# A change to a kernel

A Trainium2 kernel in Tile. Each change is traced through the code before it is run; then its result is given, and at the end why.

## The inputs

From the reference program:

~~~python
D_MODEL = 2048
BATCH = 1
SEQ = 256
DEPTH = 1
CHUNK = 64
Q_BLOCK = 128
NORM_EPS = 1e-6
ROPE_THETA = 10000.0
MASK_VALUE = -1e30
HG_HEADS = 4
HG_DK = 128
HG_DV = 128
HG_WIDTH = HG_HEADS * HG_DV
SB_HEADS = 6
SB_DH = 128
SB_WIDTH = SB_HEADS * SB_DH
MLA_HEADS = 6
MLA_NOPE = 128
MLA_ROPE = 64
MLA_V = 128
MLA_Q_RANK = 512
MLA_KV_RANK = 256
MLA_WIDTH = MLA_HEADS * MLA_V
MIX_WIDTH = HG_WIDTH + SB_WIDTH + MLA_WIDTH
IN_SIZES = (HG_HEADS * HG_DK, HG_HEADS * HG_DK, HG_WIDTH, HG_WIDTH,
            SB_WIDTH, SB_WIDTH, SB_WIDTH, MLA_Q_RANK, MLA_KV_RANK + MLA_ROPE)
IN_COLS = 4 * HG_WIDTH + 3 * SB_WIDTH + MLA_Q_RANK + MLA_KV_RANK + MLA_ROPE
D_FF = ((8 * D_MODEL + 3 * 256 - 1) // (3 * 256)) * 256
kernel_name = 'hybrid_hgrn2_stickbreak_mla_block'
_first_inputs = setup_inputs
_narrow_inputs = setup_inputs
~~~

The reference program's inputs, by name, type and shape:

~~~text
x: float32 [1, 256, 2048]
positions: int32 [1, 256]
attn_norm_g: float32 [1, 2048]
w_in: float32 [1, 2048, 5184]
hg_lower_bounds: float32 [1, 512]
hg_norm_g: float32 [1, 512]
sb_norm_g: float32 [1, 768]
mla_q_norm_g: float32 [1, 512]
mla_w_uq: float32 [1, 512, 1152]
mla_kv_norm_g: float32 [1, 256]
mla_w_ukv: float32 [1, 256, 1536]
mla_out_norm_g: float32 [1, 768]
w_o: float32 [1, 2048, 2048]
ffn_norm_g: float32 [1, 2048]
w_gate: float32 [1, 2048, 5632]
w_up: float32 [1, 2048, 5632]
w_down: float32 [1, 5632, 2048]
final_norm_g: float32 [2048]
~~~

## The kernel

This version passes the check below.

~~~python
import math
from contextlib import ExitStack
import numpy as np
import concourse.bass as bass
import concourse.tile as tile
from concourse import mybir
F32 = mybir.dt.float32
F32R = mybir.dt.float32r
BF16 = mybir.dt.bfloat16
I32 = mybir.dt.int32
AF = mybir.ActivationFunctionType
ALU = mybir.AluOpType
AX = mybir.AxisListType
P = 128
D = 2048
S = 256
DFF = 5632
EPS = 1e-6
LEVELS = (64, 32, 16, 8, 4, 2, 1)
C_HQ, C_HF, C_HI, C_HG = 0, 512, 1024, 1536
C_SQ, C_SK, C_SV, C_CQ, C_CKV = 2048, 2816, 3584, 4352, 4864
G_ATTN, G_FFN, G_HG, G_SB, G_MLA, G_QN, G_KVN, G_END = 0, 16, 32, 36, 42, 48, 52, 54
K_ID, K_T, K_NU, K_NO, K_PM, K_ONE, K_FR, K_END = 0, 128, 256, 384, 512, 640, 641, 642
ROWS = {"w_in": 2048, "w_uq": 512, "w_ukv": 256, "w_o": 2048, "w_gate": 2048, "w_up": 2048, "w_down": 5632}
CUTS = {"w_in": 4 * (512,) + 6 * (384,) + (512, 320), "w_uq": 3 * (384,), "w_ukv": 4 * (384,), "w_o": 4 * (512,),
        "w_gate": 11 * (512,), "w_up": 11 * (512,), "w_down": 4 * (512,)}
def _turn_parts():
    from fractions import Fraction
    two_pi = Fraction("6.28318530717958647692528676655900576839433879875021164194988918461563281257")
    rest, parts = 1 / two_pi, []
    for _ in range(5):
        e = math.floor(math.log2(abs(float(rest))))
        unit = Fraction(2) ** (e - 11)
        part = round(rest / unit) * unit
        parts.append(float(part))
        rest -= part
    return parts
TURN = _turn_parts()
AHEAD = 400
WIDTH = 2
SABBUFS = 3
WARM = 9
MAGIC = 12582912.0
LOGEXP = "natural_log_exp_and_others"
def build(tc, x, xT, pos, gains, fgain, lbraw, w_in, w_uq, w_ukv, w_o, w_gate, w_up, w_down, cst, msk, out, dbg=None):
    nc = tc.nc
    pe, act, dve, pool, sp = nc.tensor, nc.scalar, nc.vector, nc.gpsimd, nc.sync
    dbg = dbg or {}
    es = ExitStack()
    cons = es.enter_context(tc.tile_pool(name="cons", bufs=1))
    slabp = es.enter_context(tc.tile_pool(name="slabp", bufs=4))
    actp = es.enter_context(tc.tile_pool(name="actp", bufs=16))
    resid = es.enter_context(tc.tile_pool(name="resid", bufs=1))
    small = es.enter_context(tc.tile_pool(name="small", bufs=1))
    psA = es.enter_context(tc.tile_pool(name="psA", bufs=4, space=bass.MemoryType.PSUM))
    psM = es.enter_context(tc.tile_pool(name="psM", bufs=4, space=bass.MemoryType.PSUM))
    uid = [0]
    def nm(s):
        uid[0] += 1
        return f"{s}_{uid[0]}"
    def acc_tile():
        return [psA.tile([P, 512], F32, name=nm("acc"), tag="acc") for _ in range(2)]
    def bank():
        return psM.tile([P, 512], F32, name=nm("bank"), tag="bank")
    def act_tile():
        return actp.tile([P, 2, 2, 256], F32R, name=nm("at"), tag="at")
    def sm(n, tag="sm", bufs=24):
        return small.tile([P, n], F32, name=nm(tag), tag=tag, bufs=bufs)
    def tt(o, a, b, op):
        dve.tensor_tensor(o, a, b, op=op)
    def stt(o, a, s, b, op0, op1):
        dve.scalar_tensor_tensor(o, a, s, b, op0=op0, op1=op1)
    def ts(o, a, s1, op0, s2=None, op1=None):
        if op1 is None:
            dve.tensor_scalar(o, a, s1, None, op0=op0)
        else:
            dve.tensor_scalar(o, a, s1, s2, op0=op0, op1=op1)
    ahead = [0]
    def split_w(w, r0, c0, n, pieces=1, between=None):
        raw = slabp.tile([P, 2, 512], F32, name=nm("raw"), tag="raw", bufs=4)
        with tc.high_priority(offset=ahead[0]):
            hi = slabp.tile([P, 2, 512], F32R, name=nm("hi"), tag="hi")
            lo = slabp.tile([P, 2, 512], F32R, name=nm("lo"), tag="lo")
            at = ROWS[w.tensor.name] * c0 + r0 * n
            wv = w[at:at + 2 * P * n].rearrange("(p t c) -> p t c", p=P, t=2)
            for j in range(pieces):
                js = slice(j * 2 // pieces, (j + 1) * 2 // pieces)
                if between and j:
                    between(j)
                sp.dma_start(raw[:, js, :n], wv[:, js, :])
            for j in range(pieces):
                js = slice(j * 2 // pieces, (j + 1) * 2 // pieces)
                act.copy(hi[:, js, :n], raw[:, js, :n])
                tt(lo[:, js, :n], raw[:, js, :n], hi[:, js, :n].bitcast(F32), ALU.subtract)
        return hi, lo
    def gemm_slab(acc, w, r0, c0, n, at, start, stop, pieces=1, between=None):
        gemm_mm(acc, split_w(w, r0, c0, n, pieces, between), n, at, start, stop)
        tick()
    tasks = []
    spawn = tasks.append
    def tick():
        for t in tasks[:WIDTH]:
            if next(t, tasks) is tasks:
                tasks.remove(t)
    def pause(n):
        for _ in range(n):
            yield
    def flush():
        while tasks:
            tick()
    def gemm_mm(acc, hilo, n, at, start, stop, bs=(0, 1), cs=None):
        hi, lo = hilo
        cs = cs or slice(0, n)
        for b in bs:
            for j in range(2):
                o = acc[b][:, cs]
                ah = at[:, 0, j, b * P:(b + 1) * P]
                al = at[:, 1, j, b * P:(b + 1) * P]
                pe.matmul(o, lhsT=ah, rhs=hi[:, j, cs], start=start and j == 0, stop=False)
                pe.matmul(o, lhsT=ah, rhs=lo[:, j, cs], start=False, stop=False)
                pe.matmul(o, lhsT=al, rhs=hi[:, j, cs], start=False, stop=stop and j == 1)
    def split_act(dst, j, src, g):
        act.activation(dst[:, 0, j, :], src, AF.Copy, scale=g)
        stt(dst[:, 1, j, :], src, g, dst[:, 0, j, :].bitcast(F32), ALU.mult, ALU.subtract)
    def ptt(o, a, b, op):
        pool.tensor_tensor(o, a, b, op=op)
    def pts(o, a, s1, op0, s2=None, op1=None):
        if op1 is None:
            pool.tensor_scalar(o, a, s1, None, op0=op0)
        else:
            pool.tensor_scalar(o, a, s1, s2, op0=op0, op1=op1)
    expo = cons.tile([P, 8], F32, name="expo")
    pool.memset(expo, -0.5)
    def rsqrt_mean(ss, n, cols):
        v = sm(cols)
        ts(v, ss, 1.0 / n, ALU.mult, EPS, ALU.add)
        r = sm(cols)
        pool.tensor_tensor(r, v, expo[:, :cols], op=ALU.pow)
        return r
    gcol = cons.tile([P, G_END], F32, name="gcol")
    sp.dma_start(gcol, gains)
    def gc(base, i):
        return gcol[:, base + i:base + i + 1]
    mix = tc.tile_pool(name="mix", bufs=1)
    mp = mix.__enter__()
    def big(tag, shape=(P, 2, 512), dt=F32, bufs=1):
        return mp.tile(list(shape), dt, name=nm(tag), tag=tag, bufs=bufs)
    zeros = big("sab", (P, 512), BF16, bufs=SABBUFS)
    pool.memset(zeros, 0.0)
    idle = bank()
    for _ in range(WARM):
        pe.matmul(idle, lhsT=zeros[:, 0:P], rhs=zeros, start=True, stop=True)
    K = cons.tile([P, K_END], F32, name="cst")
    M = big("msk", (P, len(LEVELS), P), I32)
    xts = []
    r1ps = bank()
    sqs = big("scx", (P, 2, 256))
    def load_x(i):
        raw = big(("L1", "L2", "L3", "L4", "L5", "L6", "L7", "L0")[i], (P, 2, 256))
        at = act_tile()
        xv = xT[i * 65536:(i + 1) * 65536].rearrange("(p t n) -> p t n", p=P, t=2)
        pieces = 2 if i == 0 else 1
        def piece(p):
            js = slice(p * 2 // pieces, (p + 1) * 2 // pieces)
            sp.dma_start(raw[:, js, :], xv[:, js, :])
            for j in range(js.start, js.stop):
                split_act(at, j, raw[:, j, :], gc(G_ATTN, 2 * i + j))
        piece(0)
        xts.append((at, raw))
        return piece
    def sumsq_x(i):
        raw = xts[i][1]
        if i == 0:
            act.activation(sqs, raw, AF.Square)
            return
        sq = big("on", (P, 2, 256), bufs=2)
        act.activation(sq, raw, AF.Square)
        pool.tensor_tensor(sqs, sqs, sq, op=ALU.add)
        if i == 7:
            for b in range(2):
                for j in range(2):
                    pe.matmul(r1ps[:, b:b + 1], lhsT=sqs[:, j, b * P:(b + 1) * P], rhs=K[:, K_ONE:K_ONE + 1],
                              start=(j == 0), stop=(j == 1))
    def proj_in(c0, n, hook=None):
        acc = acc_tile()
        for i in range(8):
            rest = hook(i) if hook else None
            gemm_slab(acc, w_in, i * 256, c0, n, xts[i][0], i == 0, i == 7, 2 if hook else 1, rest)
        return acc
    def transpose4(src, dst=None):
        ps = bank()
        for j, row in enumerate(src):
            for b, s in enumerate(row):
                pe.transpose(ps[:, j * 256 + b * P: j * 256 + (b + 1) * P], s, K[:, K_ID:K_ID + P])
        return ps
    act.preload_act_table_set(LOGEXP)
    lb = big("qk2", (P, 512), bufs=2)
    oml = big("qk2", (P, 512), bufs=2)
    def lower_bounds():
        lt = big("sq", (P, 512), bufs=2)
        sp.dma_start(lb, lbraw.partition_broadcast(P))
        tt(lb, lb, lb, ALU.subtract)
        act.activation(lt, lb, AF.Exp)
        act.activation(lt, lt, AF.Ln)
        tt(lb, lb, lt, ALU.subtract)
        act.activation(lb, lb, AF.Exp)
        tt(lb, lb, lb, ALU.subtract)
        ts(oml, lb, -1.0, ALU.mult, 1.0, ALU.add)
    def first_hook(i):
        piece = load_x(i)
        if i == 6:
            sp.dma_start(K, cst)
        if i >= 1:
            sumsq_x(i - 1)
        if i == 7:
            lower_bounds()
        return piece if i == 0 else None
    acc = proj_in(C_HF, 512, first_hook)
    ahead[0] = AHEAD
    sumsq_x(7)
    ss1 = sm(2)
    act.copy(ss1, r1ps[:, 0:2])
    r1 = rsqrt_mean(ss1, D, 2)
    nr1 = sm(2, "nr1", 1)
    ts(nr1, r1, -1.0, ALU.mult)
    rq1 = sm(2, "rq1", 1)
    ts(rq1, r1, 128.0 ** -0.5, ALU.mult)
    sp.dma_start(M, msk)
    def rt(i):
        return resid.tile([P, 2, 512], F32, name=nm("R"), tag=f"R{i}")
    posi = big("sA", (P, 256), bufs=6).bitcast(I32)
    sp.dma_start(posi, pos.partition_broadcast(P))
    ang = big("sA", (P, 256), bufs=6)
    tc.keep_in_program_order(pool.tensor_copy(ang, posi))
    pts(ang, ang, K[:, K_FR:K_FR + 1], ALU.mult)
    angh = big("spl", (P, 256), F32R, bufs=SABBUFS)
    act.copy(angh, ang)
    angh = angh.bitcast(F32)
    angl = big("spl", (P, 256), bufs=SABBUFS)
    ptt(angl, ang, angh, ALU.subtract)
    fr = big("cs", (P, 2, 256))
    turn = fr[:, 1, :]
    pool.memset(turn, 0.0)
    tmp0 = big("sA", (P, 256), bufs=6)
    tmp1 = big("sA", (P, 256), bufs=6)
    for src, cnt in ((angh, 5), (angl, 4)):
        for k in range(cnt):
            pts(tmp0, src, TURN[k], ALU.mult, MAGIC, ALU.add)
            pts(tmp0, tmp0, -MAGIC, ALU.add)
            pts(tmp1, src, TURN[k], ALU.mult)
            ptt(tmp1, tmp1, tmp0, ALU.subtract)
            ptt(turn, turn, tmp1, ALU.add)
            pts(tmp0, turn, MAGIC, ALU.add, -MAGIC, ALU.add)
            ptt(turn, turn, tmp0, ALU.subtract)
    pts(fr[:, 0, :], turn, 0.25, ALU.add)
    pts(tmp0, fr[:, 0, :], MAGIC, ALU.add, -MAGIC, ALU.add)
    ptt(fr[:, 0, :], fr[:, 0, :], tmp0, ALU.subtract)
    pts(fr, fr, 0.49999994, ALU.min, -0.49999994, ALU.max)
    f = rt(0)
    kn = big("L0")
    for b in range(2):
        act.activation(f[:, b, :], acc[b], AF.Sigmoid, scale=r1[:, b:b + 1])
        act.activation(kn[:, b, :], acc[b], AF.Sigmoid, scale=nr1[:, b:b + 1])
    tc.keep_in_program_order(act.preload_act_table_set(LOGEXP))
    omlb = oml.unsqueeze(1).broadcast_to([P, 2, 512])
    lbb = lb.unsqueeze(1).broadcast_to([P, 2, 512])
    tt(f, f, omlb, ALU.mult)
    tt(f, f, lbb, ALU.add)
    la = rt(1)
    lc = rt(2)
    ts(la, f, 2.0 ** -60, ALU.max)
    act.activation(la, la, AF.Ln)
    ts(lc, f, 2.0 ** 60, ALU.mult, 1.0, ALU.min)
    ts(lc, lc, 2.0 ** -64, ALU.max)
    act.activation(lc, lc, AF.Ln)
    tt(la, la, lc, ALU.add)
    tt(kn, kn, omlb, ALU.mult)
    gT = big("L1", (P, 4, 256))
    kT = big("L2", (P, 4, 256))
    def natural_T(dst, src, hp):
        ps = transpose4([[src[:, b, (2 * hp + j) * P:(2 * hp + j + 1) * P] for b in range(2)] for j in range(2)])
        act.copy(dst[:, 2 * hp:2 * hp + 2, :], ps.rearrange("p (h n) -> p h n", h=2))
    def hg_decay():
        yield from pause(6)
        for hp in range(2):
            ps = bank()
            for j in range(2):
                h = 2 * hp + j
                for b in range(2):
                    pe.matmul(ps[:, j * 256 + b * P: j * 256 + (b + 1) * P], lhsT=la[:, b, h * P:(h + 1) * P],
                              rhs=K[:, K_T:K_T + P], start=True, stop=True)
            act.copy(gT[:, 2 * hp:2 * hp + 2, :], ps.rearrange("p (h n) -> p h n", h=2))
            natural_T(kT, kn, hp)
    spawn(hg_decay())
    acc = proj_in(C_HQ, 512)
    qn = big("L3")
    qT = big("L4", (P, 4, 256))
    for b in range(2):
        act.activation(qn[:, b, :], acc[b], AF.Copy, scale=r1[:, b:b + 1])
    def halves(t, m):
        v = t.rearrange("p h (n two m) -> p (h n) two m", two=2, m=m)
        return v[:, :, 0, :], v[:, :, 1, :]
    sc = big("L5", (P, 8, P))
    S = big("qk2", (P, 4, P), bufs=2)
    scx = big("scx", (P, 4, 128))
    def level_parts(li):
        m = LEVELS[li]
        n = 1024 // (2 * m)
        E = rt(li % 2).rearrange("p a (h n) -> p (a h) n", n=256)
        X = (rt(3) if li == 0 else rt(2) if li % 2 else big("L6")).rearrange("p a (h n) -> p (a h) n", n=256)
        g0, g1 = halves(gT, m)
        e0, e1 = halves(E, m)
        ref = g0[:, :, m - 1:m].broadcast_to([P, n, m])
        tt(e0, ref, g0, ALU.subtract)
        if m == 64:
            act.activation(e0, e0, AF.Exp)
            act.activation(e1, g1, AF.Exp)
        else:
            tt(e1, g1, ref, ALU.subtract)
            act.activation(E, E, AF.Exp)
        k0, _ = halves(kT, m)
        _, q1 = halves(qT, m)
        x0, x1 = halves(X, m)
        tt(x0, e0, k0, ALU.mult)
        tt(x1[:, n // 2:], e1[:, :n // 2], q1[:, :n // 2], ALU.mult)
        tt(x1[:, :n // 2], e1[:, n // 2:], q1[:, n // 2:], ALU.mult)
        return X
    def level_scores(li, X):
        ps = bank()
        W = X.rearrange("p h (b n) -> p (h b) n", b=2)
        for u in range(4):
            pe.matmul(ps[:, u * P:(u + 1) * P], lhsT=W[:, u, :], rhs=W[:, 4 + u, :], start=True, stop=True)
        pv = ps.rearrange("p (u n) -> p u n", u=4)
        if li == 0:
            dve.tensor_copy(S, pv)
        else:
            dve.copy_predicated(S, M[:, li:li + 1, :].broadcast_to([P, 4, P]), pv)
    def settle_scores():
        ps = bank()
        for u in range(4):
            pe.transpose(ps[:, u * P:(u + 1) * P], S[:, u, :], K[:, K_ID:K_ID + P])
        upper = M[:, 0:1, :].broadcast_to([P, 4, P])
        dve.copy_predicated(sc[:, 0:4, :], upper, S)
        dve.copy_predicated(sc[:, 4:8, :], upper, ps.rearrange("p (u n) -> p u n", u=4))
    def cross_parts(X64):
        eg = sm(8, "eg", 1).rearrange("p (h c) -> p h c", c=2)
        act.activation(eg, gT[:, :, 127:192:64], AF.Exp)
        ec = big("ec", (P, 4, 128))
        tt(ec[:, :, 0:64], gT[:, :, 127:128].broadcast_to([P, 4, 64]), gT[:, :, 64:128], ALU.subtract)
        act.activation(ec[:, :, 0:64], ec[:, :, 0:64], AF.Exp)
        act.activation(ec[:, :, 64:128], gT[:, :, 128:192], AF.Exp)
        kc = big("kc", (P, 4, 128))
        qc = big("qc", (P, 4, 128))
        tt(kc[:, :, 0:64], X64[:, :, 0:64], eg[:, :, 0:1].broadcast_to([P, 4, 64]), ALU.mult)
        tt(kc[:, :, 64:128], ec[:, :, 0:64], kT[:, :, 64:128], ALU.mult)
        tt(qc[:, :, 0:64], ec[:, :, 64:128], qT[:, :, 128:192], ALU.mult)
        for o, i in ((0, 2), (2, 0)):
            tt(qc[:, o:o + 2, 64:128], X64[:, i:i + 2, 192:256], eg[:, o:o + 2, 1:2].broadcast_to([P, 2, 64]), ALU.mult)
        return kc, qc
    def hg_scores():
        yield
        for hp in range(2):
            natural_T(qT, qn, hp)
        qk = rt(3)
        tt(qk, qn, kn, ALU.mult)
        dg = sm(8, "dg", 1)
        for b in range(2):
            dve.tensor_reduce(dg.rearrange("p (h b) -> p b h", b=2)[:, b, :], qk[:, b, :].rearrange("p (h k) -> p h k", h=4),
                              axis=AX.X, op=ALU.add)
        tt(sc, K[:, K_ID:K_ID + P].unsqueeze(1).broadcast_to([P, 8, P]),
           dg.unsqueeze(2).broadcast_to([P, 8, P]), ALU.mult)
        X = level_parts(0)
        yield
        kc, qc = cross_parts(X)
        yield
        for li in range(len(LEVELS)):
            nxt = level_parts(li + 1) if li + 1 < len(LEVELS) else None
            if li == 1:
                ps = bank()
                for h in range(4):
                    pe.matmul(ps[:, h * P:(h + 1) * P], lhsT=kc[:, h, :], rhs=qc[:, h, :], start=True, stop=True)
                act.copy(scx, ps.rearrange("p (h n) -> p h n", h=4))
            level_scores(li, X)
            X = nxt
            yield
            if li % 2:
                yield
        settle_scores()
    spawn(hg_scores())
    acc = proj_in(C_HI, 512)
    hv = big("L7")
    for b in range(2):
        act.activation(hv[:, b, :], acc[b], AF.Copy, scale=r1[:, b:b + 1])
    def finish(po, g0, rS=None, gate=None):
        po = po.rearrange("p (b h v) -> p (b h) v", b=2, h=2)
        sq = big("sq", (P, 512), bufs=2).rearrange("p (r v) -> p r v", r=4)
        act.activation(sq, po, AF.Square)
        ss = sm(4)
        dve.tensor_reduce(ss, sq, axis=AX.X, op=ALU.add)
        if rS is not None:
            tt(ss, ss, rS, ALU.mult)
            tt(ss, ss, rS, ALU.mult)
        r = rsqrt_mean(ss, P, 4)
        if rS is not None:
            r2 = sm(4)
            tt(r2, r, rS, ALU.mult)
            r = r2
        on = big("on", (P, 512), bufs=2).rearrange("p (r v) -> p r v", r=4)
        tt(on, po, r.unsqueeze(2).broadcast_to([P, 4, P]), ALU.mult)
        if gate is not None:
            tt(on.rearrange("p (b h) v -> p b h v", b=2), on.rearrange("p (b h) v -> p b h v", b=2),
               gate.rearrange("p b (h v) -> p b h v", h=2), ALU.mult)
        return on
    mixT = {}
    def deliver(on, k, g0):
        ps = transpose4([[on[:, 2 * b + h, :] for b in range(2)] for h in range(2)])
        at = act_tile()
        for h in range(2):
            split_act(at, h, ps[:, h * 256:(h + 1) * 256], gc(g0, h))
        mixT[k] = at
    acc = proj_in(C_HG, 512)
    flush()
    hg = big("L3")
    for b in range(2):
        act.activation(hg[:, b, :], acc[b], AF.Silu, scale=r1[:, b:b + 1])
    def hg_out(hp):
        po = bank()
        for b in range(2):
            for j in range(2):
                h = 2 * hp + j
                o = po[:, b * 256 + j * P: b * 256 + (j + 1) * P]
                pe.matmul(o, lhsT=sc[:, 2 * h + b, :], rhs=hv[:, b, h * P:(h + 1) * P], start=True, stop=(b == 0))
                if b == 1:
                    pe.matmul(o, lhsT=scx[:, h, :], rhs=hv[:, 0, h * P:(h + 1) * P], start=False, stop=True)
        on = finish(po, G_HG + 2 * hp, gate=hg[:, :, hp * 256:(hp + 1) * 256])
        yield from pause(2 + hp)
        deliver(on, hp, G_HG + 2 * hp)
    spawn(hg_out(0))
    spawn(hg_out(1))
    acc = proj_in(C_CQ, 512)
    cq = big("L0")
    ssq = sm(2)
    for b in range(2):
        act.activation(cq[:, b, :], acc[b], AF.Copy, scale=r1[:, b:b + 1])
        junk = big("sq", (P, 512), bufs=2)
        act.activation(junk, cq[:, b, :], AF.Square, accum_out=ssq[:, b:b + 1])
    rq = rsqrt_mean(ssq, 512, 2)
    for b in range(2):
        ts(cq[:, b, :], cq[:, b, :], rq[:, b:b + 1], ALU.mult)
    cqT = []
    def cq_T():
        yield
        yield
        for i in range(2):
            ps = transpose4([[cq[:, b, (2 * i + j) * P:(2 * i + j + 1) * P] for b in range(2)] for j in range(2)])
            at = act_tile()
            for j in range(2):
                split_act(at, j, ps[:, j * 256:(j + 1) * 256], gc(G_QN, 2 * i + j))
            cqT.append(at)
    spawn(cq_T())
    acc = proj_in(C_CKV, 320)
    flush()
    ckv = rt(3)[:, :, 0:384]
    sskv = sm(2)
    for b in range(2):
        act.activation(ckv[:, b, 0:320], acc[b][:, 0:320], AF.Copy, scale=r1[:, b:b + 1])
        dve.tensor_copy(ckv[:, b, 320:384], ckv[:, b, 256:320])
        junk = big("sq", (P, 512), bufs=2)
        act.activation(junk[:, 0:256], ckv[:, b, 0:256], AF.Square, accum_out=sskv[:, b:b + 1])
    rkv = rsqrt_mean(sskv, 256, 2)
    for b in range(2):
        ts(ckv[:, b, 0:256], ckv[:, b, 0:256], rkv[:, b:b + 1], ALU.mult)
    rope = big("L6", (P, 4, 256))
    tc.keep_in_program_order(act.activation(fr, fr, AF.Sin, scale=6.2831845))
    tc.keep_in_program_order(act.preload_act_table_set(LOGEXP))
    cosb = fr[:, 0:1, :]
    sinb = fr[:, 1:2, :]
    def up_T(w, c0, ats, dst, n):
        hl = [split_w(w, i * 256, c0, n * P) for i in range(len(ats))]
        a = [t.rearrange("p (c n) -> p c n", n=256) for t in acc_tile()]
        last = 2 * len(ats) - 1
        for h in range(n):
            o = a[h // 2][:, h % 2, :]
            ws = slice(h * P, (h + 1) * P)
            for i, at in enumerate(ats):
                hi, lo = hl[i]
                for j in range(2):
                    pe.matmul(o, lhsT=hi[:, j, ws], rhs=at[:, 0, j, :], start=(2 * i + j == 0), stop=False)
                    pe.matmul(o, lhsT=hi[:, j, ws], rhs=at[:, 1, j, :], start=False, stop=False)
                    pe.matmul(o, lhsT=lo[:, j, ws], rhs=at[:, 0, j, :], start=False, stop=(2 * i + j == last))
        act.copy(dst[:, 0:2, :], a[0].rearrange("p c n -> p (c n)"))
        act.copy(dst[:, 2:3, :], a[1][:, 0:1, :])
    nu = big("nu", (P, P), F32R)
    act.copy(nu, K[:, K_NU:K_NU + P])
    sqk = {}
    sbA = {}
    def sb_proj(nme, g):
        c0, r = {"q": (C_SQ, rq1), "k": (C_SK, r1), "v": (C_SV, r1)}[nme]
        a = proj_in(c0 + g * 384, 384)
        t = big(("L0", "L4")[g], (P, 2, 384)) if nme == "v" else rt(2 * g + (nme == "k"))[:, :, 0:384]
        for b in range(2):
            act.activation(t[:, b, :], a[b][:, :384], AF.Copy, scale=r[:, b:b + 1])
        sqk[nme, g] = t
    def select_diag(t):
        v = t.rearrange("p (c n) -> p c n", n=P)[:, 0:3:2, :]
        pool.affine_select(v, v, pattern=[[0, 2], [1, P]], compare_op=ALU.is_gt, fill=0.0, base=0, channel_multiplier=-1)
    def sb_scores(h):
        g, hh = divmod(h, 3)
        cs = slice(hh * P, (hh + 1) * P)
        ps = transpose4([[sqk[nme, g][:, b, cs] for b in range(2)] for nme in "qk"])
        qk2 = big("qk2", (P, 2, 256), bufs=2)
        act.copy(qk2, ps.rearrange("p (a n) -> p a n", a=2))
        yield
        z = bank()
        pe.matmul(z[:, 0:256], lhsT=qk2[:, 1, 0:P], rhs=qk2[:, 0, :], start=True, stop=False, skip_group_check=True)
        pe.matmul(z[:, 256:384], lhsT=qk2[:, 1, P:256], rhs=qk2[:, 0, P:256], start=False, stop=False, skip_group_check=True)
        ab = big("sab", (P, 384), bufs=SABBUFS)
        act.activation(ab, z[:, 0:384], AF.Abs)
        act.activation(ab, ab, AF.Exp, scale=-1.0)
        act.activation(ab, ab, AF.Ln, bias=1.0)
        spl = big("spl", (P, 384), bufs=SABBUFS)
        stt(spl, z[:, 0:384], 0.0, ab, ALU.max, ALU.add)
        select_diag(spl)
        sph = big("sq", (P, 384), F32R, bufs=2)
        act.copy(sph, spl)
        sl = big("on", (P, 384), F32R, bufs=2)
        tt(sl, spl, sph.bitcast(F32), ALU.subtract)
        yield from pause(3)
        pe.matmul(z[:, 0:384], lhsT=nu, rhs=sph, start=False, stop=False, skip_group_check=True)
        pe.matmul(z[:, 0:384], lhsT=nu, rhs=sl, start=False, stop=False, skip_group_check=True)
        pe.matmul(z[:, 128:256], lhsT=K[:, K_NO:K_NO + P], rhs=spl[:, 256:384], start=False, stop=True, skip_group_check=True)
        A = big("sA", (P, 384), bufs=6)
        act.activation(A, z[:, 0:384], AF.Exp)
        select_diag(A)
        sbA[h] = A
    def sb_out(pair):
        po = bank()
        for b in range(2):
            for j in range(2):
                h = 2 * pair + j
                g, hh = divmod(h, 3)
                v = sqk["v", g]
                A = sbA[h]
                cs = slice(hh * P, (hh + 1) * P)
                o = po[:, b * 256 + j * P: b * 256 + (j + 1) * P]
                pe.matmul(o, lhsT=A[:, b * P:(b + 1) * P], rhs=v[:, 0, cs], start=True, stop=(b == 0))
                if b == 1:
                    pe.matmul(o, lhsT=A[:, 256:384], rhs=v[:, 1, cs], start=False, stop=True)
        on = finish(po, G_SB + 2 * pair)
        yield
        yield
        deliver(on, 2 + pair, G_SB + 2 * pair)
    qnT = [big("L2", (P, 3, 256)), big("L1", (P, 3, 256))]
    knT = [big("L4", (P, 3, 256)), big("L5", (P, 3, 256))]
    mv = [big("L7", (P, 2, 384)), big("L3", (P, 2, 384))]
    ckvT = act_tile()
    def mla_proj():
        yield
        ps = transpose4([[ckv[:, b, j * P:(j + 1) * P] for b in range(2)] for j in range(2)])
        for j in range(2):
            split_act(ckvT, j, ps[:, j * 256:(j + 1) * 256], gc(G_KVN, j))
        ps = transpose4([[ckv[:, b, 256:384] for b in range(2)]])
        act.copy(rope[:, 3, :], ps[:, 0:256])
        up_T(w_uq, 768, cqT, rope[:, 0:3, :], 3)
        yield
        yield
        sw = []
        for i in range(2):
            ps = bank()
            for j in range(2):
                pe.matmul(ps[:, j * 256:(j + 1) * 256], lhsT=K[:, K_PM:K_PM + P], rhs=rope[:, 2 * i + j, :], start=True, stop=True)
            sw.append(ps)
        for i in range(2):
            t = big("sq", (P, 2, 256), bufs=2)
            tt(t, sw[i].rearrange("p (a n) -> p a n", a=2), sinb.broadcast_to([P, 2, 256]), ALU.mult)
            rv = rope[:, 2 * i:2 * i + 2, :]
            tt(rv, rv, cosb.broadcast_to([P, 2, 256]), ALU.mult)
            tt(rv, rv, t, ALU.add)
        for g in range(2):
            yield
            up_T(w_uq, g * 384, cqT, qnT[g], 3)
        for g in range(2):
            yield
            up_T(w_ukv, g * 384, [ckvT], knT[g], 3)
            a = acc_tile()
            gemm_mm(a, split_w(w_ukv, 0, 768 + g * 384, 384), 384, ckvT, True, True)
            for b in range(2):
                act.copy(mv[g][:, b, :], a[b][:, 0:384])
    scale = 192.0 ** -0.5
    def mla_pair(pair):
        S4 = sm(4)
        heads = [(2 * pair + j, *divmod(2 * pair + j, 3)) for j in range(2)]
        pr = []
        for j, (h, g, hh) in enumerate(heads):
            bp = slice(64 * (h % 2), 64 * (h % 2) + 64)
            s = bank()
            for c0, tb, ns in ((0, 0, 128), (128, 1, 256)):
                tsl = slice(tb * P, (tb + 1) * P)
                o = s[:, c0:c0 + ns]
                pe.matmul(o, lhsT=qnT[g][:, hh, tsl], rhs=knT[g][:, hh, 0:ns], start=True, stop=False)
                pe.matmul(o, lhsT=rope[bp, h // 2, tsl], rhs=rope[bp, 3, 0:ns], start=False, stop=True)
            dve.memset(s[0:64, 64:128], -1e30)
            dve.memset(s[0:64, 320:384], -1e30)
            mx = sm(2)
            dve.tensor_reduce(mx[:, 0:1], s[:, 0:128], axis=AX.X, op=ALU.max)
            dve.tensor_reduce(mx[:, 1:2], s[:, 128:384], axis=AX.X, op=ALU.max)
            ts(mx, mx, -scale, ALU.mult)
            p = big("sab", (P, 384), bufs=SABBUFS)
            act.activation(p[:, 0:128], s[:, 0:128], AF.Exp, bias=mx[:, 0:1], scale=scale, accum_out=S4[:, j:j + 1])
            act.activation(p[:, 128:384], s[:, 128:384], AF.Exp, bias=mx[:, 1:2], scale=scale, accum_out=S4[:, 2 + j:3 + j])
            pr.append(p)
        yield
        yield
        pTs = []
        for p in pr:
            ps = bank()
            for i in range(3):
                pe.transpose(ps[:, i * P:(i + 1) * P], p[:, i * P:(i + 1) * P], K[:, K_ID:K_ID + P])
            pT = big("spl", (P, 384), bufs=SABBUFS)
            act.copy(pT, ps[:, 0:384])
            pTs.append(pT)
        yield
        po = bank()
        for j, (h, g, hh) in enumerate(heads):
            pT = pTs[j]
            cs = slice(hh * P, (hh + 1) * P)
            pe.matmul(po[:, j * P:(j + 1) * P], lhsT=pT[:, 0:P], rhs=mv[g][:, 0, cs], start=True, stop=True)
            o = po[:, 256 + j * P:256 + (j + 1) * P]
            pe.matmul(o, lhsT=pT[:, P:256], rhs=mv[g][:, 0, cs], start=True, stop=False)
            pe.matmul(o, lhsT=pT[:, 256:384], rhs=mv[g][:, 1, cs], start=False, stop=True)
        rS = sm(4)
        dve.reciprocal(rS, S4)
        on = finish(po, G_MLA + 2 * pair, rS=rS)
        yield
        yield
        deliver(on, 5 + pair, G_MLA + 2 * pair)
    spawn(mla_proj())
    sb_proj("q", 0)
    sb_proj("k", 0)
    flush()
    for i in range(3):
        spawn(sb_scores(i))
        spawn(mla_pair(i))
    sb_proj("q", 1)
    sb_proj("k", 1)
    for h in range(3, 6):
        spawn(sb_scores(h))
    sb_proj("v", 0)
    flush()
    spawn(sb_out(0))
    sb_proj("v", 1)
    flush()
    spawn(sb_out(1))
    spawn(sb_out(2))
    x2 = []
    for g in range(4):
        t = rt(g)
        sp.dma_start(t, x[:, g * 512:(g + 1) * 512].rearrange("(b p) c -> p b c", p=P))
        x2.append(t)
    x2T = {}
    ss2 = sm(8, "ss2", 1)
    early = (0, 1, 5, 6, 7)
    finalk = (2, 3, 4)
    def wo_part(a, g, ks, first, last):
        for i, k in enumerate(ks):
            gemm_slab(a, w_o, k * 256, g * 512, 512, mixT[k], first and i == 0, last and i == len(ks) - 1)
    accs = [acc_tile(), acc_tile()]
    for g in range(2):
        wo_part(accs[g], g, early, True, False)
    flush()
    if "mixT" in dbg:
        for i in range(8):
            sp.dma_start(dbg["mixT"][i], mixT[i].bitcast(F32))
    mix.__exit__(None, None, None)
    late = es.enter_context(tc.tile_pool(name="late", bufs=2))
    def wo_end(a, g):
        t = x2[g]
        for b in range(2):
            tt(t[:, b, :], t[:, b, :], a[b], ALU.add)
            junk = late.tile([P, 512], F32, name=nm("junk"), tag="junk", bufs=1)
            act.activation(junk, t[:, b, :], AF.Square, accum_out=ss2[:, 2 * g + b:2 * g + b + 1])
        def turn_x2():
            yield
            for i in range(2):
                ps = transpose4([[t[:, b, (2 * i + j) * P:(2 * i + j + 1) * P] for b in range(2)] for j in range(2)])
                at = act_tile()
                for j in range(2):
                    split_act(at, j, ps[:, j * 256:(j + 1) * 256], gc(G_FFN, 4 * g + 2 * i + j))
                x2T[2 * g + i] = at
        spawn(turn_x2())
    for g in range(2):
        wo_part(accs[g], g, finalk, False, True)
        wo_end(accs[g], g)
    for g in range(2, 4):
        a = acc_tile()
        wo_part(a, g, early, True, False)
        wo_part(a, g, finalk, False, True)
        wo_end(a, g)
    if "x2" in dbg:
        for g in range(4):
            sp.dma_start(dbg["x2"][:, g * 512:(g + 1) * 512].rearrange("(b p) c -> p b c", p=P), x2[g])
    ssum = sm(2)
    dve.tensor_reduce(ssum, ss2.rearrange("p (g b) -> p b g", b=2), axis=AX.X, op=ALU.add)
    r2 = rsqrt_mean(ssum, D, 2)
    hid = {}
    def ff(w, c0):
        a = acc_tile()
        for i in range(8):
            gemm_slab(a, w, i * 256, c0, 512, x2T[i], i == 0, i == 7)
        return a
    def turn_hid(g, hh):
        yield
        for i in range(2):
            ps = transpose4([[hh[:, b, (2 * i + j) * P:(2 * i + j + 1) * P] for b in range(2)] for j in range(2)])
            n = 2 * g + i
            at = act_tile() if n < 8 else late.tile([P, 2, 2, 256], F32R, name=nm("ht"), tag="ht", bufs=14)
            pv = ps.rearrange("p (j n) -> p j n", j=2)
            act.copy(at[:, 0, :, :], pv)
            tt(at[:, 1, :, :], pv, at[:, 0, :, :].bitcast(F32), ALU.subtract)
            hid[n] = at
    for g in range(11):
        a = ff(w_gate, g * 512)
        sg = late.tile([P, 2, 512], F32, name=nm("sg"), tag="sg", bufs=1)
        for b in range(2):
            act.activation(sg[:, b, :], a[b], AF.Silu, scale=r2[:, b:b + 1])
        a = ff(w_up, g * 512)
        hh = late.tile([P, 2, 512], F32, name=nm("hh"), tag="hh", bufs=1)
        for b in range(2):
            stt(hh[:, b, :], a[b], r2[:, b:b + 1], sg[:, b, :], ALU.mult, ALU.mult)
        spawn(turn_hid(g, hh))
    gf = late.tile([P, D], F32, name="gf", bufs=1)
    sp.dma_start(gf, fgain.partition_broadcast(P))
    ss3 = sm(10, "ss3", 1)
    def settle(g, b, a, cs, col):
        tb = x2[g][:, b, cs]
        tt(tb, tb, a[b][:, cs], ALU.add)
        junk = late.tile([P, 512], F32, name=nm("junk"), tag="junk", bufs=1)
        act.activation(junk[:, cs], tb, AF.Square, accum_out=ss3[:, 5 * b + col:5 * b + col + 1])
    def finish_rows(b, cols):
        ssum = sm(1)
        dve.tensor_reduce(ssum, ss3[:, 5 * b:5 * b + cols], axis=AX.X, op=ALU.add)
        r3 = rsqrt_mean(ssum, D, 1)
        for k in range(4):
            o = x2[k][:, b, :]
            if k in (0, 2):
                act.activation(o, o, AF.Copy, scale=r3)
            elif k == 3:
                stt(o, o, r3, gf[:, k * 512:], ALU.mult, ALU.mult)
            else:
                ts(o, o, r3, ALU.mult)
            sp.dma_start(out[b * P:(b + 1) * P, k * 512:(k + 1) * 512], o)
    whole, left, right = slice(0, 512), slice(0, 256), slice(256, 512)
    for g in range(4):
        a = acc_tile()
        held = 4 if g == 3 else 0
        for k in range(22 - held):
            gemm_slab(a, w_down, k * 256, g * 512, 512, hid[k], k == 0, k == 21)
        if not held:
            for b in range(2):
                settle(g, b, a, whole, g)
                tb = x2[g][:, b, :]
                tt(tb, tb, gf[:, g * 512:(g + 1) * 512], ALU.mult)
            continue
        hl = [(k, split_w(w_down, k * 256, g * 512, 512)) for k in range(22 - held, 22)]
        for k, w in hl:
            gemm_mm(a, w, 512, hid[k], False, k == 21, (0,))
        settle(g, 0, a, whole, 3)
        finish_rows(0, 4)
        for k, w in hl:
            gemm_mm(a, w, 512, hid[k], False, k == 21, (1,), left)
        settle(g, 1, a, left, 3)
        tr = x2[g][:, 1, right]
        tt(tr, tr, a[1][:, right], ALU.add)
        a = acc_tile()
        for k, w in hl:
            gemm_mm(a, w, 512, hid[k], k == hl[0][0], k == 21, (1,), right)
        settle(g, 1, a, right, 4)
        finish_rows(1, 5)
    es.close()
def _constants():
    i = np.arange(P)
    cst = np.zeros((P, K_END), np.float32)
    cst[:, K_ID:K_ID + P] = np.eye(P)
    cst[:, K_T:K_T + P] = (i[:, None] <= i[None, :]) & (i[:, None] // 64 == i[None, :] // 64)
    cst[:, K_NU:K_NU + P] = -(i[:, None] >= i[None, :]).astype(np.float32)
    cst[:, K_NO:K_NO + P] = -1.0
    for p in range(P):
        if p % 64 < 32:
            cst[p + 32, K_PM + p] = -1.0
        else:
            cst[p - 32, K_PM + p] = 1.0
    cst[:, K_ONE] = 1.0
    cst[:, K_FR] = (10000.0 ** (-np.arange(0, 64, 2) / 64)).astype(np.float32)[i % 32]
    msk = np.zeros((P, len(LEVELS), P), np.int32)
    for li, m in enumerate(LEVELS):
        msk[:, li, :] = (i[:, None] // (2 * m) == i[None, :] // (2 * m)) & (i[:, None] // m != i[None, :] // m)
    msk[:, 0, :] = i[:, None] < i[None, :]
    return cst, msk.reshape(P, -1)
def _slabs(name, w):
    parts, c0 = [], 0
    for n in CUTS[name]:
        parts.append(w[:, c0:c0 + n].reshape(-1, 2, P, n).transpose(0, 2, 1, 3).ravel())
        c0 += n
    return np.concatenate(parts)
def arrays_of(inputs):
    g = lambda n: np.asarray(inputs[n])
    asc = np.ascontiguousarray
    col = lambda n: g(n).reshape(-1, P).T
    gains = np.concatenate([col(n) for n in ("attn_norm_g", "ffn_norm_g", "hg_norm_g", "sb_norm_g", "mla_out_norm_g",
                                             "mla_q_norm_g", "mla_kv_norm_g")], axis=1)
    uq = g("mla_w_uq")[0].reshape(512, 6, 192)
    uq = np.concatenate([uq[:, :, :128].reshape(512, 768), uq[:, :, 128:].reshape(512, 384)], axis=1)
    ukv = g("mla_w_ukv")[0].reshape(256, 6, 2, 128).transpose(0, 2, 1, 3).reshape(256, 1536)
    cst, msk = _constants()
    x = g("x")[0]
    weights = {"w_in": g("w_in")[0], "w_uq": uq, "w_ukv": ukv, "w_o": g("w_o")[0], "w_gate": g("w_gate")[0],
               "w_up": g("w_up")[0], "w_down": g("w_down")[0]}
    return {
        "x": asc(x), "xT": x.T.reshape(8, 2, P, S).transpose(0, 2, 1, 3).ravel(), "pos": asc(g("positions")[0]), "gains": asc(gains), "fgain": asc(g("final_norm_g")),
        "lbraw": asc(g("hg_lower_bounds")[0]), **{n: _slabs(n, w) for n, w in weights.items()}, "cst": cst, "msk": msk,
    }
def kernel(**inputs):
    import concourse.bacc as bacc
    from concourse.bass_utils import run_bass_kernel_spmd
    arrays = arrays_of(inputs)
    nc = bacc.Bacc("TRN2", target_bir_lowering=False, num_devices=1)
    aps = {n: nc.dram_tensor(n, a.shape, mybir.dt.from_np(a.dtype), kind="ExternalInput").ap() for n, a in arrays.items()}
    out = nc.dram_tensor("out_0_dram", (S, D), F32, kind="ExternalOutput").ap()
    with tile.TileContext(nc) as tc:
        build(tc, **aps, out=out)
    r = run_bass_kernel_spmd(nc, [arrays], core_ids=[0])
    return r.results[0]["out_0_dram"].reshape(1, S, D)
~~~

## The check

Each version is built for the chip and then run in the instruction-level simulator with its race detector on. The run must end, and the outputs must be finite and agree with the reference within bounds. A version can fail by a data race, a semaphore race, a deadlock, NaN or inf, wrong values, a read of memory that it has not written, or a refusal by the build. The simulator fills memory that was never written with NaN and refuses most reads of bytes that still belong to an earlier tile. Tile gives a tile its slot at its first write; tiles of one tag take their slots in the order in which the code first writes them, while other ready work may be reordered; a deadlock over slots is found when the kernel is built.

## Change 1, to the kernel above

~~~diff
--- before.py
+++ after.py
@@ -40,6 +40,8 @@
 WIDTH = 2
 SABBUFS = 3
 WARM = 9
+RAWS = 4
+FAST = 4
 MAGIC = 12582912.0
 LOGEXP = "natural_log_exp_and_others"
 def build(tc, x, xT, pos, gains, fgain, lbraw, w_in, w_uq, w_ukv, w_o, w_gate, w_up, w_down, cst, msk, out, dbg=None):
@@ -49,7 +51,7 @@
     es = ExitStack()
     cons = es.enter_context(tc.tile_pool(name="cons", bufs=1))
     slabp = es.enter_context(tc.tile_pool(name="slabp", bufs=4))
-    actp = es.enter_context(tc.tile_pool(name="actp", bufs=16))
+    actp = es.enter_context(tc.tile_pool(name="actp", bufs=18))
     resid = es.enter_context(tc.tile_pool(name="resid", bufs=1))
     small = es.enter_context(tc.tile_pool(name="small", bufs=1))
     psA = es.enter_context(tc.tile_pool(name="psA", bufs=4, space=bass.MemoryType.PSUM))
@@ -77,7 +79,7 @@
             dve.tensor_scalar(o, a, s1, s2, op0=op0, op1=op1)
     ahead = [0]
     def split_w(w, r0, c0, n, pieces=1, between=None):
-        raw = slabp.tile([P, 2, 512], F32, name=nm("raw"), tag="raw", bufs=4)
+        raw = slabp.tile([P, 2, 512], F32, name=nm("raw"), tag="raw", bufs=RAWS)
         with tc.high_priority(offset=ahead[0]):
             hi = slabp.tile([P, 2, 512], F32R, name=nm("hi"), tag="hi")
             lo = slabp.tile([P, 2, 512], F32R, name=nm("lo"), tag="lo")
@@ -672,21 +674,42 @@
         for i in range(8):
             sp.dma_start(dbg["mixT"][i], mixT[i].bitcast(F32))
     mix.__exit__(None, None, None)
-    late = es.enter_context(tc.tile_pool(name="late", bufs=2))
+    dram = es.enter_context(tc.tile_pool(name="dram", bufs=1, space=bass.MemoryType.DRAM))
+    x2kept = []
+    ffp = es.enter_context(tc.tile_pool(name="ffp", bufs=2))
     def wo_end(a, g):
         t = x2[g]
         for b in range(2):
             tt(t[:, b, :], t[:, b, :], a[b], ALU.add)
-            junk = late.tile([P, 512], F32, name=nm("junk"), tag="junk", bufs=1)
+            junk = ffp.tile([P, 512], F32, name=nm("s1"), tag="s1", bufs=1)
             act.activation(junk, t[:, b, :], AF.Square, accum_out=ss2[:, 2 * g + b:2 * g + b + 1])
+        kept = dram.tile([P, 2, 512], F32, name=nm("kept"), tag=f"kept{g}", bufs=1)
+        act.dma_start(kept, t)
+        x2kept.append(kept)
         def turn_x2():
             yield
             for i in range(2):
+                n = 2 * g + i
                 ps = transpose4([[t[:, b, (2 * i + j) * P:(2 * i + j + 1) * P] for b in range(2)] for j in range(2)])
-                at = act_tile()
+                if n >= FAST:
+                    at = act_tile()
+                    for j in range(2):
+                        split_act(at, j, ps[:, j * 256:(j + 1) * 256], gc(G_FFN, 2 * n + j))
+                    x2T[n] = at
+                    continue
+                A = ffp.tile([P, 8, P], F32, name=nm("T"), tag="T")
                 for j in range(2):
-                    split_act(at, j, ps[:, j * 256:(j + 1) * 256], gc(G_FFN, 4 * g + 2 * i + j))
-                x2T[2 * g + i] = at
+                    act.activation(A[:, 2 * j:2 * j + 2, :], ps[:, j * 256:(j + 1) * 256].rearrange("p (b n) -> p b n", b=2),
+                                   AF.Copy, scale=gc(G_FFN, 2 * n + j))
+                tt(A[:, 4, :], A[:, 1, :], A[:, 3, :], ALU.add)
+                tt(A[:, 5, :], A[:, 4, :], A[:, 0, :], ALU.subtract)
+                tt(A[:, 6, :], A[:, 1, :], A[:, 0, :], ALU.subtract)
+                tt(A[:, 7, :], A[:, 2, :], A[:, 5, :], ALU.subtract)
+                ah = actp.tile([P, 8, P], F32R, name=nm("at"), tag="at")
+                al = actp.tile([P, 8, P], F32R, name=nm("at"), tag="at")
+                act.copy(ah, A)
+                tt(al, A, ah.bitcast(F32), ALU.subtract)
+                x2T[n] = (ah, al)
         spawn(turn_x2())
     for g in range(2):
         wo_part(accs[g], g, finalk, False, True)
@@ -702,39 +725,120 @@
     ssum = sm(2)
     dve.tensor_reduce(ssum, ss2.rearrange("p (g b) -> p b g", b=2), axis=AX.X, op=ALU.add)
     r2 = rsqrt_mean(ssum, D, 2)
+    def acc1():
+        return psA.tile([P, 512], F32, name=nm("acc"), tag="acc")
+    def load(w, r0, c0, spare=False):
+        if spare:
+            raw = ffp.tile([P, 2, 512], F32, name=nm("rawb"), tag="rawb", bufs=RAWS)
+        else:
+            raw = slabp.tile([P, 2, 512], F32, name=nm("raw"), tag="raw", bufs=RAWS)
+        at = ROWS[w.tensor.name] * c0 + r0 * 512
+        sp.dma_start(raw, w[at:at + 2 * P * 512].rearrange("(p t c) -> p t c", p=P, t=2))
+        return raw
+    def halve(src, js, hi=None, lo=None):
+        hi = hi or slabp.tile([P, 2, 512], F32R, name=nm("hi"), tag="hi")
+        lo = lo or slabp.tile([P, 2, 512], F32R, name=nm("lo"), tag="lo")
+        act.copy(hi[:, js, :], src[:, js, :])
+        tt(lo[:, js, :], src[:, js, :], hi[:, js, :].bitcast(F32), ALU.subtract)
+        return hi, lo
+    def fast_weights(wa, wb, r0, c0):
+        with tc.high_priority(offset=ahead[0]):
+            ra, rb = load(wa, r0, c0), load(wb, r0, c0, True)
+            T = ffp.tile([P, 4, 512], F32, name=nm("T"), tag="T")
+            ptt(T[:, 0, :], rb[:, 0, :], ra[:, 0, :], ALU.subtract)
+            ptt(T[:, 1, :], rb[:, 0, :], rb[:, 1, :], ALU.subtract)
+            tt(T[:, 2, :], rb[:, 1, :], T[:, 0, :], ALU.subtract)
+            ptt(T[:, 3, :], ra[:, 1, :], T[:, 2, :], ALU.subtract)
+            a = halve(ra, slice(0, 2))
+            b = halve(rb, slice(1, 2))
+            hT = ffp.tile([P, 4, 512], F32R, name=nm("hT"), tag="hT")
+            lT = ffp.tile([P, 4, 512], F32R, name=nm("lT"), tag="lT")
+            for js in (slice(0, 2), slice(2, 4)):
+                halve(T, js, hT, lT)
+        return a, b, (hT, lT)
+    PRODUCTS = (("p1", 0, 0, 0), ("p6", 5, 2, 2), ("p7", 6, 2, 1), ("p5", 4, 2, 0),
+                ("c11", 2, 0, 1), ("c21", 3, 2, 3), ("c12", 7, 1, 1))
+    def fast_unit(accs, ws, forms, start):
+        ah, al = forms
+        for name, f, which, k in PRODUCTS:
+            hi, lo = ws[which]
+            o = accs[name]
+            last = name[0] == "p" and start == "last"
+            pe.matmul(o, lhsT=ah[:, f, :], rhs=hi[:, k, :], start=start is True, stop=False)
+            pe.matmul(o, lhsT=ah[:, f, :], rhs=lo[:, k, :], start=False, stop=False)
+            pe.matmul(o, lhsT=al[:, f, :], rhs=hi[:, k, :], start=False, stop=last)
+    def plain_unit(accs, wa, wb, at, start, stop):
+        for nme, b, (hi, lo) in (("c11", 0, wa), ("c21", 1, wa), ("c12", 0, wb), ("c22", 1, wb)):
+            o = accs[nme]
+            for j in range(2):
+                ah = at[:, 0, j, b * P:(b + 1) * P]
+                al = at[:, 1, j, b * P:(b + 1) * P]
+                pe.matmul(o, lhsT=ah, rhs=hi[:, j, :], start=start and nme == "c22" and j == 0, stop=False)
+                pe.matmul(o, lhsT=ah, rhs=lo[:, j, :], start=False, stop=False)
+                pe.matmul(o, lhsT=al, rhs=hi[:, j, :], start=False, stop=stop and j == 1)
+    def part(tag, bufs=1):
+        return ffp.tile([P, 512], F32, name=nm(tag), tag=tag, bufs=bufs)
+    def turn_hid(g, hs):
+        if g < 6:
+            f = actp.tile([P, 2, 512], F32, name=nm("at"), tag="at")
+        elif g < 10:
+            f = rt(g - 6)
+        else:
+            f = ffp.tile([P, 2, 512], F32, name=nm("hf"), tag="hf", bufs=1)
+        for i in range(2):
+            ps = transpose4([[hs[b][:, (2 * i + j) * P:(2 * i + j + 1) * P] for b in range(2)] for j in range(2)])
+            act.copy(f[:, i, :], ps)
+            hidf[2 * g + i] = f[:, i, :]
+            yield
+    hidf = {}
+    for g in range(11):
+        accs = {}
+        for i in range(FAST):
+            ws = fast_weights(w_gate, w_up, i * 256, g * 512)
+            if not accs:
+                for n in ("p1", "p6", "p7", "p5"):
+                    accs[n] = bank()
+                for n in ("c11", "c21", "c12", "c22"):
+                    accs[n] = acc1()
+            fast_unit(accs, ws, x2T[i], True if i == 0 else "last" if i == FAST - 1 else False)
+        u1, u3, u2, u4 = part("s1"), part("u3"), part("u2", 2), part("v", 2)
+        act.copy(u1, accs["p1"])
+        tt(u2, u1, accs["p6"], ALU.add)
+        tt(u3, u2, accs["p7"], ALU.add)
+        tt(u2, u2, accs["p5"], ALU.add)
+        tt(u4, u3, accs["p5"], ALU.add)
+        for i in range(FAST, 8):
+            with tc.high_priority(offset=ahead[0]):
+                wa = halve(load(w_gate, i * 256, g * 512), slice(0, 2))
+                wb = halve(load(w_up, i * 256, g * 512, True), slice(0, 2))
+            plain_unit(accs, wa, wb, x2T[i], i == FAST, i == 7)
+            if g == 0 and i == FAST:
+                flush()
+            tick()
+        for b, (ug, cg, uu, cu) in enumerate(((u1, "c11", u2, "c12"), (u3, "c21", u4, "c22"))):
+            tt(ug, ug, accs[cg], ALU.add)
+            act.activation(ug, ug, AF.Silu, scale=r2[:, b:b + 1])
+            tt(uu, uu, accs[cu], ALU.add)
+            stt(uu, uu, r2[:, b:b + 1], ug, ALU.mult, ALU.mult)
+        spawn(turn_hid(g, (u2, u4)))
     hid = {}
-    def ff(w, c0):
-        a = acc_tile()
-        for i in range(8):
-            gemm_slab(a, w, i * 256, c0, 512, x2T[i], i == 0, i == 7)
-        return a
-    def turn_hid(g, hh):
-        yield
-        for i in range(2):
-            ps = transpose4([[hh[:, b, (2 * i + j) * P:(2 * i + j + 1) * P] for b in range(2)] for j in range(2)])
-            n = 2 * g + i
-            at = act_tile() if n < 8 else late.tile([P, 2, 2, 256], F32R, name=nm("ht"), tag="ht", bufs=14)
-            pv = ps.rearrange("p (j n) -> p j n", j=2)
-            act.copy(at[:, 0, :, :], pv)
-            tt(at[:, 1, :, :], pv, at[:, 0, :, :].bitcast(F32), ALU.subtract)
-            hid[n] = at
-    for g in range(11):
-        a = ff(w_gate, g * 512)
-        sg = late.tile([P, 2, 512], F32, name=nm("sg"), tag="sg", bufs=1)
-        for b in range(2):
-            act.activation(sg[:, b, :], a[b], AF.Silu, scale=r2[:, b:b + 1])
-        a = ff(w_up, g * 512)
-        hh = late.tile([P, 2, 512], F32, name=nm("hh"), tag="hh", bufs=1)
-        for b in range(2):
-            stt(hh[:, b, :], a[b], r2[:, b:b + 1], sg[:, b, :], ALU.mult, ALU.mult)
-        spawn(turn_hid(g, hh))
-    gf = late.tile([P, D], F32, name="gf", bufs=1)
-    sp.dma_start(gf, fgain.partition_broadcast(P))
+    pairs = []
+    def split_hid(n):
+        if n < 18:
+            at = act_tile()
+        else:
+            if n % 2 == 0:
+                pairs.append(ffp.tile([P, 2, 2, 2, 256], F32R, name=nm("T"), tag="T"))
+            at = pairs[-1][:, n % 2]
+        f = hidf[n].rearrange("p (j n) -> p j n", j=2)
+        act.copy(at[:, 0, :, :], f)
+        tt(at[:, 1, :, :], f, at[:, 0, :, :].bitcast(F32), ALU.subtract)
+        hid[n] = at
     ss3 = sm(10, "ss3", 1)
     def settle(g, b, a, cs, col):
         tb = x2[g][:, b, cs]
         tt(tb, tb, a[b][:, cs], ALU.add)
-        junk = late.tile([P, 512], F32, name=nm("junk"), tag="junk", bufs=1)
+        junk = ffp.tile([P, 512], F32, name=nm("s1"), tag="s1", bufs=1)
         act.activation(junk[:, cs], tb, AF.Square, accum_out=ss3[:, 5 * b + col:5 * b + col + 1])
     def finish_rows(b, cols):
         ssum = sm(1)
@@ -745,21 +849,34 @@
             if k in (0, 2):
                 act.activation(o, o, AF.Copy, scale=r3)
             elif k == 3:
-                stt(o, o, r3, gf[:, k * 512:], ALU.mult, ALU.mult)
+                stt(o, o, r3, gf[k], ALU.mult, ALU.mult)
             else:
                 ts(o, o, r3, ALU.mult)
             sp.dma_start(out[b * P:(b + 1) * P, k * 512:(k + 1) * 512], o)
+    gf = []
     whole, left, right = slice(0, 512), slice(0, 256), slice(256, 512)
     for g in range(4):
         a = acc_tile()
         held = 4 if g == 3 else 0
         for k in range(22 - held):
+            if g == 0:
+                with tc.high_priority(offset=ahead[0]):
+                    split_hid(k)
+                if k in (14, 16, 18, 20):
+                    i = (k - 14) // 2
+                    x2[i] = rt(i)
+                    sp.dma_start(x2[i], x2kept[i])
             gemm_slab(a, w_down, k * 256, g * 512, 512, hid[k], k == 0, k == 21)
+        if g == 0:
+            for i in range(2):
+                t = ffp.tile([P, 2, 512], F32, name=nm("hT"), tag="hT")
+                sp.dma_start(t, fgain[i * 1024:(i + 1) * 1024].partition_broadcast(P))
+                gf += [t[:, 0, :], t[:, 1, :]]
         if not held:
             for b in range(2):
                 settle(g, b, a, whole, g)
                 tb = x2[g][:, b, :]
-                tt(tb, tb, gf[:, g * 512:(g + 1) * 512], ALU.mult)
+                tt(tb, tb, gf[g], ALU.mult)
             continue
         hl = [(k, split_w(w_down, k * 256, g * 512, 512)) for k in range(22 - held, 22)]
         for k, w in hl:
@@ -823,7 +940,7 @@
     import concourse.bacc as bacc
     from concourse.bass_utils import run_bass_kernel_spmd
     arrays = arrays_of(inputs)
-    nc = bacc.Bacc("TRN2", target_bir_lowering=False, num_devices=1)
+    nc = bacc.Bacc("TRN2", target_bir_lowering=False, num_devices=1, dynamic_dma_scratch_size=1024)
     aps = {n: nc.dram_tensor(n, a.shape, mybir.dt.from_np(a.dtype), kind="ExternalInput").ap() for n, a in arrays.items()}
     out = nc.dram_tensor("out_0_dram", (S, D), F32, kind="ExternalOutput").ap()
     with tile.TileContext(nc) as tc:
~~~

### Trace

1. The hunks, in order.
   - Constants `RAWS = 4` and `FAST = 4` are added.
   - `actp` goes from 16 to 18 slots; `raw` takes `bufs=RAWS`, still 4.
   - `late` is replaced by `dram` (tags `kept0..3`) and `ffp` (tags `s1, T, rawb, hT, lT, u3, u2, v, hf`).
   - `wo_end` spills x2 to DRAM. `turn_x2` writes eight-block forms for n<4.
   - The feed-forward becomes seven products per 2x2 block step for i<4 and plain products for i=4..7. It uses four `bank` and four `acc` PSUM tiles.
   - `turn_hid` stores unsplit hidden tiles in `at`, `R0..3` and `hf`; `split_hid` splits them in the first w_down pass.
   - x2 is reloaded at k=14,16,18,20, and `gf` becomes four half-tiles under `hT`.
   - `dynamic_dma_scratch_size=1024` is passed to `Bacc`.

2. Does SBUF still fit? Bytes per partition:
   - Kept pools: cons 32+224+2592=2848; slabp 12x4096=49152; actp 18x4096=73728; resid 16384; small 24x32+5x32+64=992.
   - ffp: s1 2048, T 16384, rawb 16384, hT 16384, lT 16384, u3 2048, u2 4096, v 4096, hf 4096, which is 81920.
   - The sum is 225024. The Trainium skill gives 224 KiB active on trn2, or 229376, less the descriptor scratch. With the scratch at 1024 the limit is about 228,200, so about 3,200 bytes remain.
   - With the default 16 KiB the sum would not fit, so the `Bacc` argument carries it. No DMA in the code is issued from `pool`, so the smaller ring has no user.
   - Before the mix exit, mix holds 77824 (eight L tiles 32768, the rest 45056), giving 143104+77824=220928, which is smaller.

3. Are the block products the right algebra? `A[:, 2j+b]` holds K-half j, row block b, so A0=A11, A1=A21, A2=A12, A3=A22. B11=ra0, B21=ra1, B12=rb0, B22=rb1.
   - A4=A21+A22, A5=A4-A11, A6=A21-A11, A7=A12-A5.
   - T0=B12-B11, T1=B12-B22, T2=B22-T0, T3=B21-T2.
   - p1=A11·B11, p6=A5·T2, p5=A4·T0. p7=A6·T1 has two sign flips that cancel. c11=A12·B21; c12=A7·B22; c21=A22·T3, the negative of the usual fourth product, so it is added.
   - u1+c11=C11; u2=p1+p6+p5 plus c12=C12; u3=p1+p6+p7 plus c21=C21; u4=u3+p5=C22.
   - The epilogue pairs (u1,c11,u2,c12) for b=0 and (u3,c21,u4,c22) for b=1, gate first. `tt(u3, u2, accs["p7"], ALU.add)` stands before `u2` gains p5, which is the order required.

4. Is `b = halve(rb, slice(1, 2))` half unwritten when read? `PRODUCTS` uses `which` 1 only in `("c12", 7, 1, 1)`, k=1. That half is written; half 0 is never read. The plain units write both halves.

5. PSUM flags. At i=0 `start is True` starts all seven tiles, each in its own bank. At i=3 `start == "last"` stops only the p tiles. Does c22 lack a start? `start and nme == "c22" and j == 0` supplies it at i=4. c11, c21 and c12 continue without a start, so their bits stay set and the plain products add. All four stop at i=7, j=1. As the Trainium skill states, the clearing covers one 2 KiB bank, so no open group loses bits to another.

6. Can the eight banks lock? The p tiles take all four `bank` slots. No `tick()` runs in the fast loop, so no transpose asks for a bank until u1..u4 have read the p tiles. At g=0 the `flush()` after i=4 also follows those reads. `turn_hid(g)` runs in the four ticks of the next g: two transposes, then the end on the third. Its banks come before the next p tiles in code order. c banks of g+1 follow the epilogue reads of g.

7. Are the forms ready when used? wo_end(0), (1) and (2) each spawn a task completed by later wo slab ticks, so x2T[0..5] exist before the feed-forward. x2T[6] and [7] come from wo_end(3); the flush runs after unit 4, while units 6 and 7 come later. Unit 5 uses x2T[5]. Gain index `2 * n + j` equals the old `4*g+2*i+j`.

8. `at` slots. While w_o runs, mixT holds 8, n=0..3 take two each (8), and n=4,5 take 2: 18, exactly the pool. n=6,7 are written after the last w_o matmul has released mixT. In the feed-forward, 4x2+4=12 forms plus six hidden tiles for g=0..5 make 18. In w_down, n=0..11 take the 12 freed slots; by n=12 the six hidden tiles have been consumed one after another, giving six for n=12..17. n=18..21 use two `T` tiles of 8192 bytes, matching its two slots. No waiting cycle appears.

9. R tiles. `rt(g - 6)` for g=6 overwrites x2[0]; its readers are the add, the Square, the transposes and `act.dma_start(kept, t)`, all recorded earlier, so Tile orders the release. Reload k=14 reuses R0, whose hidden blocks 12 and 13 were split at k=12,13; k=16, 18 and 20 follow blocks 14-15, 16-17 and 18-19. The DRAM tile is written once and read once through tile handles, so the completion wait is Tile's. `x2kept` is appended in order 0..3, and every reload precedes the settle that reads it.

10. Hidden blocks 20 and 21 live in `hf`. Is hidf[20] missing? `turn_hid(10)` is spawned after g=10 and is ticked by `gemm_slab` at k=0 and k=1; `split_hid(20)` comes at k=20.

11. Single-slot parts. `s1` serves wo_end's junk, u1 and settle's junk in code order, each dead before the next. `u2` and `v` stay live into `turn_hid`, and each has two slots; the third use comes after the first task's ticks. `rawb`, `hT` and `lT` rotate per unit with reads in the same or following unit.

12. Operand legality. `ptt` on `pool` touches only SBUF raw and T. Every `tt` has at most one PSUM input. Matmul operands are F32R written by `act.copy` or `tt`. The `fgain` DMA puts [128,1024] into [128,2,512]; the code already has `sp.dma_start(M, msk)` with [128,896] into [128,7,128], an equal element count. `gf` tiles are the last users of `hT`, two tiles in two slots, appended before the first settle; `gf[k]` with k=3 is columns 1536..2047, as before.

13. Rounding. Sums of up to four blocks are formed in fp32 and split hi/lo again (A and T), so the dropped term remains lo·lo. The cancellation costs a small factor only.

14. No fault follows from the printed lines. The riskiest new access is the reuse of `R0..3` for hidden blocks with x2 reloaded from DRAM; `sp.dma_start(x2[i], x2kept[i])`, standing after the splits of those blocks and before `settle`, closes it. What remains uncertain is the tight space and the numeric bound. The forecast is a pass.

Verdict before the run: it passes the check (chance of passing: 83 in 100).

### Result

The version passed the check. It also gave the right result on a Trainium2 chip.

## Why change 1 passed

A near version deadlocked:

~~~text
DeadlockException: Deadlock detected!
Tile T_1695_8253 (needed by I-8254, InstTensorCopy from kernel.py::831) is waiting for a slot of tag 'T' of pool 'ffp' (bufs=2); all of that tag's slots are held by T_1686_8209, T_1691_8232.
Tile hi_1781_8718 (needed by I-8721, InstTensorCopy from kernel.py::95) is waiting for a slot of tag 'hi' of pool 'slabp' (bufs=4); all of that tag's slots are held by hi_1698_8259, hi_1702_8280, hi_1771_8672, hi_1774_8690.
Tile raw_1792_8789 (needed by I-8792, InstDMACopy from kernel.py::92) is waiting for a slot of tag 'raw' of pool 'slabp' (bufs=4); all of that tag's slots are held by raw_1780_8717, raw_1783_8735, raw_1786_8753, raw_1789_8771.
[cut]
~~~

From that version to this one:

~~~diff
--- before.py
+++ after.py
@@ -823,9 +823,12 @@
         spawn(turn_hid(g, (u2, u4)))
     hid = {}
+    pairs = []
     def split_hid(n):
         if n < 18:
             at = act_tile()
         else:
-            at = ffp.tile([P, 2, 2, 256], F32R, name=nm("T"), tag="T")
+            if n % 2 == 0:
+                pairs.append(ffp.tile([P, 2, 2, 2, 256], F32R, name=nm("T"), tag="T"))
+            at = pairs[-1][:, n % 2]
         f = hidf[n].rearrange("p (j n) -> p j n", j=2)
         act.copy(at[:, 0, :, :], f)
~~~

The tight place is the last four hidden blocks in the first w_down pass. Each `hid[k]` is read in all four passes, so the tiles of n=18..21 stay live until the held matmuls of g=3. Tag `T` has two slots. The line `if n % 2 == 0:` allocates one `[P, 2, 2, 2, 256]` tile per two blocks, 8192 bytes per partition, the same as the weights' `[P, 4, 512]`. Two tiles therefore fill two slots, and `pairs[-1][:, n % 2]` gives each block its own half.

The near version called `ffp.tile([P, 2, 2, 256], ...)` for every n>=18: four long-lived tiles for two slots. Its message has the third, `T_1695_8253`, waiting while `T_1686_8209` and `T_1691_8232` hold both; these are likely blocks 20, 18 and 19. The holders free only after the held matmuls of g=3. Tag `acc` has four slots and a pass takes two, so g=2 cannot start accumulating until g=0 is settled, and that needs block 20. The waits on `hi` and `raw` are likely the prefetched w_down slabs piling up behind it.

The rule: a tile keeps its slot until its last access, and, from the task's statement and the message, Tile finds the cycle at build. The near version gives no program; the printed version passed and was right on a chip.

The trace in hindsight. Step 8 decided it: "n=18..21 use two `T` tiles of 8192 bytes, matching its two slots". The recount agrees. It did not spell out that these tiles live through all four passes, which is what makes a third `T` tile fatal.

The space total of step 2, 225024 of about 228,200 bytes, the algebra of step 3 and the 18-slot counts of step 8 also recount correctly. By the code, one sentence of step 12 is too narrow: the forms of n=4..7 are matmul operands written by `split_act`, through `act.activation` and `stt`, not by `act.copy` or `tt`; they are still F32R, so its conclusion stands. Step 13's "small factor only" was a guess without a bound; the pass settles it for the tested inputs, and the tight space left open in step 14 is settled too. Step 14 named the reuse of `R0..3` as riskiest, while the near run failed at `T`.

To carry over. When tiles that stay live across several passes are moved into a tag sized for short-lived ones, count how many are live at once against its slots, and check that no holder's last reader depends on the tile still waiting.
